# A change to a kernel

A Trainium2 kernel in raw Bass. Each change is traced through the code before it is run; then its result is given, and at the end why.

## The inputs

From the reference program:

~~~python
D_MODEL = 1024
BATCH = 1
SEQ = 512
DEPTH = 1
DEC_BATCH = 8
DEC_SEQ = 1
PAST_LEN = 2048
PAGE_SIZE = 128
MLA_HEADS = 8
MLA_NOPE = 64
MLA_ROPE = 32
MLA_V = 64
MLA_Q_RANK = 384
MLA_KV_RANK = 256
MLA_ROW = MLA_KV_RANK + MLA_ROPE
DSA_HEADS = 8
DSA_KV_HEADS = 2
DSA_HEAD_DIM = 64
DSA_GROUP = DSA_HEADS // DSA_KV_HEADS
IDX_HEADS = 8
IDX_DIM = 64
TOPK_MAX = 256
D_MIX = MLA_HEADS * MLA_V + DSA_HEADS * DSA_HEAD_DIM
N_BUCKETS = 32
MAX_DISTANCE = 128
ROPE_THETA = 10000.0
D_FF = ((8 * D_MODEL + 3 * 256 - 1) // (3 * 256)) * 256
Q_BLOCK = 128
EPS = 1e-6
IN_SPLITS = (MLA_Q_RANK, MLA_KV_RANK, MLA_ROPE,
             DSA_HEADS * DSA_HEAD_DIM, DSA_KV_HEADS * DSA_HEAD_DIM, DSA_KV_HEADS * DSA_HEAD_DIM,
             IDX_HEADS * IDX_DIM, IDX_DIM, IDX_HEADS)
D_IN = sum(IN_SPLITS)
MLA_SCALE = (MLA_NOPE + MLA_ROPE) ** -0.5
DSA_SCALE = DSA_HEAD_DIM ** -0.5
IDX_SCALE = (IDX_DIM * IDX_HEADS) ** -0.5
kernel_name = 'hymba_mla_dsa_adaln_decode_step'
~~~

The reference program's inputs, by name, type and shape:

~~~text
x_prompt: float32 [1, 512, 1024]
x_sample: float32 [8, 1, 1024]
c_prompt: float32 [1, 1024]
c_sample: float32 [8, 1024]
cache_mla: float32 [1, 160, 128, 288]
cache_kv: float32 [1, 160, 128, 2, 2, 64]
cache_idx: float32 [1, 160, 128, 64]
page_table: int32 [8, 16]
rel_bias: float32 [32, 8]
w_ada: float32 [1, 1024, 6144]
b_ada: float32 [1, 6144]
g_norm_mix: float32 [1, 1024]
g_norm_ffn: float32 [1, 1024]
w_in: float32 [1, 1024, 2024]
g_q_lat: float32 [1, 384]
w_uq: float32 [1, 384, 8, 96]
g_kv_lat: float32 [1, 256]
w_ukv: float32 [1, 256, 8, 128]
g_mla_q_nope: float32 [1, 64]
g_mla_q_rope: float32 [1, 32]
g_mla_k_nope: float32 [1, 64]
g_mla_k_rope: float32 [1, 32]
g_dsa_q: float32 [1, 64]
g_dsa_k: float32 [1, 64]
g_out: float32 [1, 1024]
w_out: float32 [1, 1024, 1024]
w_ffn_in: float32 [1, 1024, 5632]
w_ffn_out: float32 [1, 2816, 1024]
~~~

## The kernel

This version passes the check below. Parts that the changes do not touch are left out, as marked.

~~~python
from contextlib import ExitStack
import numpy as np
import concourse.bass as bass
from concourse import mybir
F32 = mybir.dt.float32
F32R = mybir.dt.float32r
I32 = mybir.dt.int32
ALU = mybir.AluOpType
ACT = mybir.ActivationFunctionType
AXX = mybir.AxisListType.X
RMAX = bass.bass_isa.ReduceOp.max
RADD = bass.bass_isa.ReduceOp.add
D, SEQ, NB, PAST, PAGE = 1024, 512, 8, 2048, 128
NPG = PAST // PAGE
H, NOPE, ROPE, VD = 8, 64, 32, 64
# ... lines 16 to 23 left out
T = SEQ + NB
HT = T // 2
KD = D // 128
# ... lines 27 to 33 left out
G_MIX, G_FFN, G_OUT, G_QL, G_KVL, G_Q, G_KN, G_KR, G_DQ, G_DK, N_GAIN = 0, 8, 16, 24, 27, 29, 30, 30, 31, 32, 33
def shape_constants():
    f = np.float32
    mats = np.zeros((6, 128, 128), f)
    mats[0] = np.eye(128)
    mats[1] = np.eye(128)[::-1]
    mats[2] = 1.0
    mats[3, :64, :64] = mats[3, 64:, 64:] = 1.0
    mats[4, :64, :64] = 1.0 / NOPE
    mats[4, 64:96, 64:96] = 1.0 / ROPE
    half = ROPE // 2
    for j in range(half):
        mats[5, 64 + half + j, 64 + j] = -1.0
        mats[5, 64 + j, 64 + half + j] = 1.0
# ... lines 48 to 66 left out
    sel = np.zeros((128, 192), f)
    sel[rows, ((rows // 8) % 2) * 32 + rows // 16] = 1.0
    sel[rows, 64 + rows % 8] = 1.0
    r64 = np.arange(64)
    sel[r64, 72 + r64 // 8] = 1.0
    sel[rows, 80] = rows % 8
    sel[rows, 96 + rows % 32] = 1.0
    sel_b = (np.arange(NB)[:, None] == (rows // 16)[None, :]).astype(f)
    return {"k_sel": sel, "k_selb": sel_b, "k_mats": mats.transpose(1, 0, 2).copy(), "k_rope": rope, "k_onehot": onehot,
# ... lines 76 to 86 left out
def build(nc, a, o):
    U = units()
    stack = ExitStack()
    with stack as ctx:
        place = {}
        def sb(name, shape, dt=F32):
            place[name] = (nc.sbuf_base + 31) // 32 * 32
            return ctx.enter_context(nc.sbuf_tensor(name, shape, dt))
# ... lines 95 to 97 left out
        def sem(name):
            if name not in sems:
                sems[name] = ctx.enter_context(nc.semaphore(name))
            return sems[name]
        xT = sb("xT", [128, KD, T])
        hT = sb("hT", [128, KD, T])
        wide = sb("wide", [128, 24, T])
        r1 = sb("r1", [128, 8320])
        qiz = sb("qiz", [128, 8, T])
        wring = sb("wring", [128, 5632])
# ... lines 108 to 112 left out
        tok = sb("tok", [128, 5, 608])
        msk = sb("msk", [128, 1152])
        wukv = sb("wukv", [128, 2, H * 128])
        rope = sb("rope", [QK, 2, T])
        mats = sb("mats", [128, 6, 128])
        modT = sb("modT", [128, 48, 9])
        amod = sb("amod", [128, 2, 8, 9])
        gT = sb("gT", [128, N_GAIN + 48])
# ... lines 121 to 124 left out
        psV = ctx.enter_context(nc.psum_tensor("psV", [128, 2, 2, 512], F32))
        ident, flip, ones = mats[:, 0, :], mats[:, 1, :], mats[:, 2, :]
        block64, block96, rot96 = mats[:, 3, :], mats[0:QK, 4, 0:QK], mats[0:QK, 5, 0:QK]
        qcat, kcat, qz = wide[:, 0:8, :], wide[:, 8:16, :], wide[:, 16:24, :]
        wflat = wide[:].rearrange("p a t -> p (a t)")
        xtok = hT[:].rearrange("p a t -> p (a t)")[:, 0:4096].rearrange("p (t d) -> p t d", t=4)
        xs9 = qiz[:].rearrange("p a t -> p (a t)")
        xsam, cin, csil, gin = xs9[0:8, 0:1024], xs9[0:9, 1024:2048], xs9[0:9, 2048:3072], xs9[0:N_GAIN + 48, 3072:3200]
        cT = r1[:, 8000:8256].rearrange("p (k c) -> p k c", k=8)
        apart = [wflat[:, 7768 + x * 256:8024 + x * 256] for x in range(2)]
        strip_sum = lambda: sel[:, 96:105]
        bT = gT[:, N_GAIN:N_GAIN + 48]
        sqx = r1[:, 0:KD * T].rearrange("p (k t) -> p k t", k=KD)
        sq = r1[:, 0:4 * T].rearrange("p (k t) -> p k t", k=4)
        raw = r1[:, 4 * T:6 * T].rearrange("p (k t) -> p k t", k=2)
        sd = r1[:, 8 * T:10 * T].rearrange("p (k t) -> p k t", k=2)
        wuq = r1[:, 10 * T:10 * T + 2304].rearrange("p (k n) -> p k n", k=3)
        qlatT = wflat[:, 8 * T:11 * T].rearrange("p (k t) -> p k t", k=3)
        rtmp = r1[:, 6 * T:7 * T]
# ... lines 144 to 146 left out
        A_SS = nA; nA += 1
# ... lines 148 to 192 left out
        rb = r1[:, 0:1024].rearrange("p (s n) -> p s n", s=2)
        vm = r1[:, 1024:3072].rearrange("p (t n) -> p t n", t=4)
        sS = r1[:, 3072:4608].rearrange("p (s n) -> p s n", s=3)
        sP = r1[:, 4608:6144].rearrange("p (s n) -> p s n", s=3)
        sPT = r1[:, 6144:7680].rearrange("p (s n) -> p s n", s=3)
        ohn, g8, rbias = r1[0:32, 3072:3456], r1[0:8, 3456:3840], r1[0:32, 3840:3848]
# ... lines 199 to 201 left out
        trev, toep = wring[:, 0:2048], wring[:, 2050:4098]
        by_sample = lambda x: wring[:, x * 136:(x + 1) * 136].rearrange("p (b s) -> p b s", b=NB)
        sct, key_i, key_hi, key_lo, above, equal, before = (by_sample(x) for x in range(7))
        as_int = lambda w: w.bitcast(I32)
        thr, cand, step_up, counts, room = (wring[:, 952 + 8 * x:960 + 8 * x] for x in range(5))
        ends = wring[:, 992:1008]
        earlier = wring[:, 1008:1136]
        totals = psA[:, 0, 1, :]
        ip = r1[:, 3848:5896].rearrange("p (s n) -> p s n", s=2)
        kiT = r1[:, 0:1024].rearrange("p (s n) -> p s n", s=2)
        irel = r1[:, 6144:7168]
        w1 = r1[:, 7168:8320]
        sel = sb("sel", [128, 192])
# ... lines 215 to 231 left out
        bm64, s64, ohf = r1[0:64, 0:2049], r1[0:64, 2049:4098], r1[0:32, 2049:4098]
        qs8 = r1[0:NB, 3072:3840]
        pgs = wflat[:, 0:9216].rearrange("p (s j n) -> p s j n", s=2, j=NPG)
        kx = [psV[:, x, :, 0:260] for x in range(2)]
        lps = [psA[:, x, 0, :] for x in range(2)]
        krps, ropeps, latp = psA[:, 0, 1, :], psA[:, 1, 1, 0:128], psA[:, 1, 1, 0:256]
        sq2 = [wring[:, 3072 + x * 512:3584 + x * 512] for x in range(2)]
        krow, krT, ropeS = wflat[:, 11264:11776], wring[:, 4096:4608], wring[:, 4608:4736]
# ... lines 240 to 242 left out
        pm32 = [r1[:, 6208 + x * 544:6752 + x * 544].rearrange("p (j h) -> p j h", h=32) for x in range(2)]
# ... lines 244 to 248 left out
        kdT = wring[:, 3072:4096].rearrange("p (s n) -> p s n", s=2)
        ptd = wring[:, 4096:5184].rearrange("p (j r) -> p j r", j=17)
        ptb = wring[:, 5184:5456].rearrange("p (s j h) -> p s j h", s=2, j=17)
        olb = r1[:, 4160:6208].rearrange("p (b r) -> p b r", b=NB)
        olT = wflat[:, 11776:11904].rearrange("p (k r) -> p k r", k=2)
        kvp = [w.rearrange("p (j n) -> p j n", j=NPG) for w in (qflat[:, 0:4096], wflat[:, 0:4096], wflat[:, 4608:8704])]
        V_ORDER = (6, 7, 5, 0, 1, 2, 3, 4)
        V_LOADS = [16 * n for n in (3, 3, 2, 4, 4, 3, 5, 5)]
        od = wflat[0:8, 9728:10752].rearrange("p (b n) -> p b n", b=NB)
        odT = wflat[:, 10752:10816].rearrange("p (b h) -> p b h", b=NB)
# ... lines 259 to 266 left out
        r1_r, wring_r = rounded("r1", [128, 8320]), rounded("wring", [128, 5632])
        hT_r, qiz_r, wide_r = rounded("hT", [128, KD, T]), rounded("qiz", [128, 8, T]), rounded("wide", [128, 24, T])
        wide_flat_r = wide_r[:].rearrange("p a t -> p (a t)")
        tok_r, wukv_r = rounded("tok", [128, 5 * 608]), rounded("wukv", [128, 2 * H * 128])
# ... lines 271 to 275 left out
        msk_r = rounded("msk", [128, 1152])
        winraw = [wring[:, s * 1024:(s + 1) * 1024] for s in range(4)]
        winlow = [wring_r[:, s * 1024:(s + 1) * 1024] for s in range(4)]
        winhigh = [wring_r[:, 4096:5120], msk_r[:, 0:1024]]
        wraw = [wring[:, s * 1024:(s + 1) * 1024] for s in range(SPLIT)]
        wlow = [wring_r[:, s * 1024:(s + 1) * 1024] for s in range(SPLIT)]
        whigh = [r1_r[:, 5200 + s * 1024:6224 + s * 1024] for s in range(3)] + [wring_r[:, 4096:5120]]
        WD = KF // 2 * 128
        draw = [wring[:, s * WD:(s + 1) * WD] for s in range(SPLIT)]
        dlow = [wring_r[:, s * WD:(s + 1) * WD] for s in range(SPLIT)]
        qizflat_r = qiz_r[:].rearrange("p a t -> p (a t)")
        dhigh = [qizflat_r[:, 0:WD], qizflat_r[:, WD:2 * WD], r1_r[:, 5200:5200 + WD], r1_r[:, 5200 + WD:5200 + 2 * WD]]
        xhigh, xlow = qiz_r, hT_r
        alow = wide_r
        ahigh = ([r1_r[:, k * T:(k + 1) * T] for k in range(8)] + [wide_r[:, 22 + k, :] for k in range(2)] +
                 [tok_r[:, k * T:(k + 1) * T] for k in range(5)] + [wukv_r[:, k * T:(k + 1) * T] for k in range(3)] +
                 [latT_r[:, k, :] for k in range(2)] + [kT_r[:], vT_r[:]])
        pieces = lambda w: w.rearrange("p (k n) -> p k n", n=128)
        sa = lambda n: psA[:, n % 2]
# ... lines 295 to 303 stand in the diff
        kr_spread, tokens_stored = sem("kr_spread"), sem("tokens_stored")
        sq_written = sem("sq_written")
        idx_acc, bias_loaded, bias_out, trev_loaded, toep_done = sem("idx_acc"), sem("bias_loaded"), sem("bias_out"), sem("trev_loaded"), sem("toep_done")
        mask_done, stats_ready, exp_done, p_ready, pv_done, o_free = (sem(x) for x in ("mask_done", "stats_ready", "exp_done", "p_ready", "pv_done", "o_free"))
        mixed, sq2_written, x_new, h2_scaled, h2_done = (sem(x) for x in ("mixed", "sq2_written", "x_new", "h2_scaled", "h2_done"))
        y_stored = [sem(f"y_stored{s}") for s in range(2)]
        ptab_loaded, qs_gained, w1_ready, irel_ready, wz_ready, pn_ready = (sem(x) for x in (
            "ptab_loaded", "qs_gained", "w1_ready", "irel_ready", "wz_ready", "pn_ready"))
        far_loaded, mask_out, mask_back, top_done, bm_ready = (sem(x) for x in ("far_loaded", "mask_out", "mask_back", "top_done", "bm_ready"))
        idx_pages = [sem(f"idx_pages{x}") for x in range(2)]
        mla_pages = [sem(f"mla_pages{x}") for x in range(2)]
        kv_rows = [sem(f"kv_rows{x}") for x in range(3)]
        lat_turned, lat_high, lat_split, kx_full, kx_squared, kx_dotted, page_sums, ss_ready = (sem(x) for x in (
            "lat_turned", "lat_high", "lat_split", "kx_full", "kx_squared", "kx_dotted", "page_sums", "ss_ready"))
        kr_packed, kr_turned, kr_taken, rope_full, rope_taken, rope_read = (sem(x) for x in (
            "kr_packed", "kr_turned", "kr_taken", "rope_full", "rope_taken", "rope_read"))
        aq_rounded, aq_done, qrope_zero, qrope_done, tab_high, tab_done, tab_q, ssn_ready, ssn_root = (sem(x) for x in (
            "aq_rounded", "aq_done", "qrope_zero", "qrope_done", "tab_high", "tab_done", "tab_q", "ssn_ready", "ssn_root"))
        smax, gmax, shifted, p_exp, psum_ready, gsum, pm_ready = (sem(x) for x in ("smax", "gmax", "shifted", "p_exp", "psum_ready", "gsum", "pm_ready"))
        lat_pv, lat_out, s64_ready, p64_exp, p64_ready, ptb_ready, d_pv, d_out = (sem(x) for x in (
            "lat_pv", "lat_out", "s64_ready", "p64_exp", "p64_ready", "ptb_ready", "d_pv", "d_out"))
        rows_ready = sem("rows_ready")
        new_score, new_in, cnt_ready, cnt_total = (sem(x) for x in ("new_score", "new_in", "cnt_ready", "cnt_total"))
        totals_read = sem("totals_read")
        STEPS = 32
        mix_s, neg_set, new_sums = sem("mix_s"), sem("neg_set"), sem("new_sums")
        tail_w = [sem(f"tail_w{s}") for s in range(4)]
        down_w = [sem(f"down_w{s}") for s in range(4)]
        down_used, w_high, w_split, x_high, x_split, a_high, a_split = (sem(x) for x in ("down_used", "w_high", "w_split", "x_high", "x_split", "a_high", "a_split"))
        in_high, in_split, h_high, h_split = (sem(x) for x in ("in_high", "in_split", "h_high", "h_split"))
        normed = [i for i in range(len(U)) if kind(U[i][0]) in NORMED]
        roped = [i for i in range(len(U)) if kind(U[i][0]) in ROPED]
        UI = {U[i][0]: i for i in range(len(U))}
        def gain_col(name, t):
            k = kind(name)
# ... lines 339 to 370 stand in the diff
            sp.dma_start(selb[:], a["k_selb"]).then_inc(const_loaded, 16)
            sp.dma_start(onlyc[:], a["k_only"]).then_inc(const_loaded, 16)
            for r in range(8):
                sp.dma_start(ptab[r:128:8, :], bass.AP(a["page_table"].tensor, 0, [[1, NPG], [NPG, NB]]),
# ... lines 375 to 381 stand in the diff
                name = U[i][0]
                k = kind(name)
                j = int(name[-1]) if name[-1].isdigit() else 0
                if k == "q":
                    parts = [(0, C_Q + j * 64, 64), (64, C_Q + (j + 4) * 64, 64)]
                elif k == "kidx":
                    parts = [(0, C_KI, 64), (64, C_KI, 64)]
                elif k == "widx":
                    parts = [(0, C_WI, 8), (8, 0, 120)]
                else:
                    c = {"qlat": t * 128, "v": C_V, "kvlat": C_KV + t * 128, "krope": C_KR - 64, "k": C_K,
                         "qi": C_QI + j * 128}[k]
                    parts = [(0, c, 128)]
# ... lines 395 to 405 stand in the diff
            sp.dma_start(rbias, a["rel_bias"]).then_inc(bias_loaded, 16)
            sp.wait_ge(v_free, V_BIAS + 1)
            sp.dma_start(bias_rows, g8).then_inc(bias_out, 16)
            sp.wait_ge(bias_out, 16)
            sp.dma_start(trev.rearrange("p (h n) -> p h n", h=H),
                         bass.AP(bias_rows.tensor, 0, [[1, 128], [384, 8], [1, 256]])).then_inc(trev_loaded, 16)
            sp_decode(sp)
            sp_tail(sp)
        class Link:
            def __init__(self, v):
                self.v, self.n = v, 0
            def __call__(self, ins):
                self.n += 1
                ins.then_inc(dve_chain, 1)
                self.v.wait_ge(dve_chain, self.n)
        def sp_decode(sp):
            sp.wait_ge(new_score, 1)
            sp.dma_start(sct[127:128, :, NPG:NPG + 1], small[0:NB, 32:33], allow_slow_non_contiguous=True).then_inc(new_in, 16)
            sp.wait_ge(top_done, 1)
# ... lines 425 to 470 left out
                sp.wait_ge(a_free, A_Y + t + 1)
                dst = o["y_p"][0, t * 128:(t + 1) * 128, :] if t < 4 else o["y_s"][:, 0, :]
                sp.dma_start(dst, yt[0:w, t % 2, :]).then_inc(y_stored[t % 2], 16)
            sp.wait_ge(y_stored[0], 48)
            sp.wait_ge(y_stored[1], 32)
        def win_count(n):
            c = 0
            for m in range(n % 4, n + 1, 4):
                k = kind(U[win_tiles[m][0]][0])
                c += 4 if k in ("q", "kidx", "widx") else 2
            return 16 * c
        def pe_program(pe):
            def sumsq(job, src, need, count):
                if job >= 2:
                    pe.wait_ge(a_free, job - 1)
                pe.wait_ge(need, count)
                for hf in range(2):
                    for k in range(KD):
# ... lines 489 to 495 stand in the diff
                out = sa(n).rearrange("p b n -> p (b n)")
                if j < 4:
                    for k in range(KD):
                        mm = pe.transpose(out[:, k * 128:(k + 1) * 128], xtok[:, j, k * 128:(k + 1) * 128], ident)
                elif j == 4:
                    for k in range(KD):
                        mm = pe.transpose(out[:, k * 8:k * 8 + 8], xsam[:, k * 128:(k + 1) * 128], ident[0:8, 0:8])
                elif j == 5:
                    pe.wait_ge(c_silu, 1)
# ... lines 505 to 518 stand in the diff
                mm.then_inc(ada_full, 1)
            def ada_turn(c):
                if c == 0:
                    pe.wait_ge(const_loaded, 16)
                pe.wait_ge(ada_part, c + 1)
                for x in range(2):
# ... lines 525 to 535 stand in the diff
                if i < len(U):
                    name, nt, rows = U[i]
                    k = kind(name)
                    j = int(name[-1]) if name[-1].isdigit() else 0
                    for t in range(nt):
                        n = A_proj[i][t]
                        pe.wait_ge(a_free, n - 1)
                        if i < 15:
                            pe.wait_ge(in_split, wn + 1)
                            high, low = pieces(winhigh[wn % 2]), pieces(winlow[wn % 4])
                            wn += 1
                            for kk in range(KD):
                                if wn == 1:
                                    pe.wait_ge(h_split, kk + 2)
                                for w, x in ((high, hT_hi), (high, hT_lo), (low, hT_hi)):
                                    for hf in range(2):
                                        mm = pe.matmul(sa(n)[:, hf, 0:HT], w[:, kk, :], x[:, kk, hf * HT:(hf + 1) * HT],
                                                       start=(kk == 0 and w is high and x is hT_hi), stop=(kk == KD - 1 and w is low),
                                                       skip_group_check=True)
# ... lines 555 to 559 left out
                        else:
                            pe.wait_ge(norm_done, normed.index(UI["kvlat"]) + 1)
                            src, nk = latT, 2
                            lhs = lambda kk: wukv[:, kk, j * 128:j * 128 + 64]
# ... lines 564 to 625 left out
            for t in range(4):
                n = A_VM + t
                pe.wait_ge(a_free, n - 1)
                for k in range(2):
                    mm = pe.matmul(sa(n)[:, 0, :], latT[:, k, t * 128:(t + 1) * 128],
                                   wukv[:, k, :].rearrange("p (h d) -> p h d", h=H)[:, :, 64:128], start=(k == 0), stop=(k == 1))
# ... lines 632 to 645 left out
            for h in range(H):
                mm = pe.transpose(sa(n)[0:NB, h // 4, (h % 4) * QK:(h % 4 + 1) * QK], qcat[0:QK, h, SEQ:T], ident[0:QK, 0:QK])
            mm.then_inc(a_full, 1)
            for k in range(2):
                pe.wait_ge(a_free, A_UT + k - 1)
                out = sa(A_UT + k).rearrange("p b n -> p (b n)")
                for h in range(H):
                    mm = pe.transpose(out[:, h * 128:(h + 1) * 128], wukv[:, k, h * 128:(h + 1) * 128], ident)
                mm.then_inc(a_full, 1)
            n = A_AQ
            pe.wait_ge(a_free, n)
            for k in range(2):
                for h in range(H):
                    c = (k * 8 + h) * 8
                    mm = pe.matmul(sa(n)[:, 0, c:c + 8], ukT[:, k, h * 128:(h + 1) * 128], qcat[0:64, h, SEQ:T], start=True, stop=True,
                                   skip_group_check=True)
            mm.then_inc(a_full, 1)
            pe.wait_ge(v_free, V_KN - 1)
            for k in range(2):
                mm = pe.matmul(sv(V_KN)[0:NB, 0, :], latT[:, k, SEQ:T],
                               wukv[:, k, :].rearrange("p (h d) -> p h d", h=H)[:, :, 0:64], start=(k == 0), stop=(k == 1))
            mm.then_inc(v_full, 1)
            pe.wait_ge(const_loaded, 80)
            pe.wait_ge(v_free, V_WC - 1)
            pe.matmul(sv(V_WC)[:, 0, 0:8], selb[:], wtok[0:NB, 4, :], start=True, stop=True).then_inc(v_full, 1)
            pe.wait_ge(v_free, V_WC)
            pe.wait_ge(pn_ready, 1)
            for h in range(H):
                mm = pe.matmul(sv(V_WC + 1)[0:NB, 0, h:h + 1], irel[:, h * 8:h * 8 + 8], ones[:, 0:1], start=True, stop=True,
                               skip_group_check=True)
            mm.then_inc(v_full, 1)
            pe.wait_ge(w1_ready, 5)
            def idx_product(n):
                b, g = divmod(n, 2)
                pe.wait_ge(a_free, A_IP + n + 1)
                return pe.matmul(sv(V_IS)[:, g, :], w1[:, b * 128:(b + 1) * 128], kiT[:, n % 2, :], start=(b == 0), stop=(b == 7),
                                 skip_group_check=True)
            for x in range(17):
                if x < 16:
                    b, g = divmod(x, 2)
                    pe.wait_ge(idx_pages[b % 2], 16 * (b // 2 + 1))
                    pe.wait_ge(a_free, A_IP + x - 1)
                    for y in range(4):
                        c = g * 512 + y * 128
                        mm = pe.transpose(sa(A_IP + x)[:, 0, y * 128:(y + 1) * 128], ip[:, b % 2, c:c + 128], ident)
# ... lines 691 to 704 left out
            for u in range(-1, NA + 2):
# ... lines 706 to 722 left out
                if u >= 2:
# ... lines 724 to 728 left out
                    for kt in range(qt + 1):
                        vv = vm[:, kt, h * 64:(h + 1) * 64] if g == 0 else tok[:, kt, 416 + (h // 4) * 64:480 + (h // 4) * 64]
                        mm = pe.matmul(psV[p0:p0 + 64, pair % 2, 1, 0:128], vv, sPT[:, (u - 2) % 3, kt * 128:(kt + 1) * 128],
# ... lines 732 to 738 left out
        def pe_decode(pe):
# ... lines 740 to 782 left out
            def weigh(b):
                pe.wait_ge(pm_ready, b + 1)
                pe.wait_ge(rope_taken, min(b + 2, NB))
                for j in range(NPG + 1):
                    rows = pgs[:, b % 2, j, 0:KVR] if j < NPG else tok[:, 4, 0:KVR]
# ... lines 788 to 811 left out
            for k in range(2):
                for b in range(NB):
                    c = k * 64 + b * 8
                    mm = pe.matmul(sa(n)[:, 0, c:c + 8], olb[:, b, k * 128:(k + 1) * 128], sel[:, 64:72], start=True, stop=True,
# ... lines 816 to 819 left out
            for h in range(H):
                for k in range(2):
                    mm = pe.matmul(sv(V_OV)[(h % 2) * 64:(h % 2) * 64 + 64, 0, (h // 2) * 8:(h // 2) * 8 + 8],
                                   wukv[:, k, h * 128 + 64:(h + 1) * 128], olT[:, k, :].rearrange("p (b h) -> p h b", b=NB)[:, h, :],
# ... lines 824 to 871 left out
            for t in range(NB):
# ... lines 873 to 877 left out
                for j in range(NPG):
                    pe.matmul(psV[0:8, par, 1, 0:128], ptb[:, par, j, :], kvp[t % 3][:, j, 128:256], start=(j == 0), stop=False, skip_group_check=True)
                pe.matmul(psV[0:8, par, 1, 0:128], ptb[0:NB, par, NPG, :], tok[0:NB, 4, 416:544], start=False, stop=True,
# ... lines 881 to 887 left out
        def pe_tail(pe):
            for g in range(2):
# ... lines 890 to 892 left out
                for hf in range(2):
                    for k in range(4):
                        mm = pe.matmul(sa(n)[:, hf, 0:HT], ones, sqx[:, 4 * g + k, hf * HT:(hf + 1) * HT], start=(k == 0), stop=(k == 3))
                mm.then_inc(a_full, 1)
            def passes(low, high, src, out, k0=0, nk=KD, last=KD, need=None):
# ... lines 898 to 918 left out
            for hf in range(2):
                for k in range(KD):
                    mm = pe.matmul(sa(n)[:, hf, 0:HT], ones, sqx[:, k, hf * HT:(hf + 1) * HT], start=(k == 0), stop=(k == KD - 1))
# ... lines 922 to 943 left out
                        pe.wait_ge(v_free, i * 2 + (V_DN + m - 1))
                    passes(pieces(dlow[s]), pieces(dhigh[s]), down, sv(V_DN + m), half * (KF // 2), KF // 2, KF,
                           need if m == 0 else None).then_inc((down_used, v_full)[half], 1)
            down_turn(0, (a_split, 1, 0))
            with pe.Fori(1, 4) as i:
                down_turn(i)
            pe.wait_ge(x_new, 16)
            for t in range(5):
                n, w = A_Y + t, (128 if t < 4 else NB)
                pe.wait_ge(a_free, n - 1)
                out = sa(n).rearrange("p b n -> p (b n)")
                for k in range(KD):
                    mm = pe.transpose(out[0:w, k * 128:(k + 1) * 128], xT[:, k, t * 128:t * 128 + w], ident)
                mm.then_inc(a_full, 1)
        SQ, s = {}, 0
        for i in normed:
            SQ[i] = s
            s += U[i][1]
# ... lines 962 to 968 stand in the diff
                act.wait_ge(a_full, n + 1)
                src = sa(n).rearrange("p b n -> p (b n)")
                if j < 4:
                    dst, src = xT[:, :, j * 128:(j + 1) * 128], src.rearrange("p (k n) -> p k n", k=KD)
                elif j == 4:
                    dst, src = xT[:, :, SEQ:T], src[:, 0:64].rearrange("p (k n) -> p k n", k=KD)
                elif j == 5:
                    dst, src = cT[:, :, 0:9], src[:, 0:72].rearrange("p (k n) -> p k n", k=KD)
                else:
                    dst, src = gT[:], src[:, 0:N_GAIN + 48]
                A(dst, src, ACT.Identity).then_inc(a_free, 1)
            act.wait_ge(a_free, A_XT[4] + 1)
            for k in range(KD):
                A(sqx[:, k, :], xT[:, k, :], ACT.Square).then_inc(sq_written, 1)
            act.wait_ge(eps_set, 1)
            act.wait_ge(a_full, A_SS + 1)
            A(halves(sd[:, 0, :]), sa(A_SS)[:, :, 0:HT], ACT.Sqrt, scale=1.0 / D, bias=epsc[:]).then_inc(a_free, 1)
            act.wait_ge(hT_done, 1)
            A(hT_hi[:, :, SEQ:T], hT[:, :, SEQ:T], ACT.Identity).then_inc(h_high, 1)
            for k in range(KD):
                act.wait_ge(hT_scaled, k + 1)
                A(hT_hi[:, k, 0:SEQ], hT[:, k, 0:SEQ], ACT.Identity, bias=modT[:, k, 0:1]).then_inc(h_high, 1)
            act.wait_ge(zeroed, 2)
            def win_high(n):
                act.wait_ge(win_w[n % 4], win_count(n))
                if n >= 2:
                    pi, pt = win_tiles[n - 2]
                    act.wait_ge(a_full, A_proj[pi][pt] + 1)
                A(winhigh[n % 2], winraw[n % 4], ACT.Identity).then_inc(in_high, 1)
            win_high(0)
            win_high(1)
            wn = 0
            for i in range(len(U) + 1):
                if i < len(U):
                    name, nt, rows = U[i]
                    k = kind(name)
# ... lines 1005 to 1015 stand in the diff
                            m = normed.index(i)
                            if k == "qlat":
                                dst = qlatT[:, t, :]
                            elif k == "kvlat":
                                dst = latT[:, t, :]
                            else:
                                if m >= 2:
                                    act.wait_ge(norm_done, m - 1)
                                dst = raw[0:rows, m % 2, :]
                            A(halves(dst), src, ACT.Identity).then_inc(a_free, 1)
                        elif k == "qi":
                            A(halves(qiz[0:64, 2 * j, :]), src[0:64], ACT.Identity)
                            A(halves(qiz[64:128, 2 * j + 1, :]), src[64:128], ACT.Identity).then_inc(a_free, 1)
                        else:
                            dst = {"v": vT[:], "kidx": kidxT[:], "widx": widxT}[k]
                            A(halves(dst), src, ACT.Identity).then_inc(a_free, 1)
                if i - 1 in A_norm:
                    name, nt, rows = U[i - 1]
# ... lines 1034 to 1041 left out
            for t in range(5):
# ... lines 1043 to 1045 left out
                A(tok[0:w, t, 0:256], sa(n)[0:w, 0, 0:256], ACT.Identity)
                A(tok[0:w, t, 256:288], sa(n)[0:w, 0, 256 + 64:256 + 96], ACT.Identity)
                A(tok[0:w, t, 288:608], sa(n)[0:w, 1, 0:320], ACT.Identity).then_inc(a_free, 1)
# ... lines 1049 to 1079 left out
            for u in range(NA + 2):
# ... lines 1081 to 1094 left out
                if u >= 3 and u % 2 == 1:
# ... lines 1096 to 1098 left out
                    A(mixT[:, 4 * g + h // 2, qt * 128:(qt + 1) * 128], psV[:, pair % 2, 1, 0:128], ACT.Identity).then_inc(o_free, 1)
            act_decode(act)
            act_tail(act)
        def act_decode(act):
# ... lines 1103 to 1176 left out
            for t, b in enumerate(V_ORDER):
                act.wait_ge(d_pv, t + 1)
                A(od[:, b, :], psV[0:8, t % 2, 1, 0:128], ACT.Identity).then_inc(d_out, 1)
            act.wait_ge(a_full, A_OD + 1)
            A(odT.rearrange("p b h -> p (b h)"), sa(A_OD)[:, 0, 0:64], ACT.Identity).then_inc(a_free, 1)
        def act_tail(act):
# ... lines 1183 to 1185 left out
            for k in range(KD):
                A(sqx[:, k, :], mixT[:, k, :], ACT.Square).then_inc(sq2_written, 1)
# ... lines 1188 to 1191 left out
            for k in range(KD):
                A(sqx[:, k, :], xT[:, k, :], ACT.Square).then_inc(sq2_written, 1)
            act.wait_ge(a_full, A_SS2 + 1)
            A(halves(sd[:, 0, :]), sa(A_SS2)[:, :, 0:HT], ACT.Sqrt, scale=1.0 / D, bias=epsc[:]).then_inc(a_free, 1)
            for k in range(KD):
# ... lines 1197 to 1210 left out
                    act.wait_ge(y_stored[t % 2], 16 * (t // 2))
                A(yt[0:w, t % 2, :], sa(n)[0:w].rearrange("p b n -> p (b n)"), ACT.Identity).then_inc(a_free, 1)
        def dve_program(v):
            link = Link(v)
            v.memset(gin, 0.0)
            v.memset(epsc[:], EPS).then_inc(eps_set, 1)
            v.memset(cT, 0.0).then_inc(c_zeroed, 1)
            def ada_sums(c):
                v.wait_ge(ada_full, c + 1)
                v.tensor_copy(apart[c % 2], psV[:, 1, c % 2, 0:256]).then_inc(ada_part, 1)
            def ada_bias(c):
                v.wait_ge(ada_sum, c + 1)
                v.tensor_tensor(modT[:, 2 * c:2 * c + 2, :], psV[:, 1, c % 2, 256:274].rearrange("p (m c) -> p m c", m=2),
                                bT[:, 2 * c:2 * c + 2].unsqueeze(2).broadcast_to([128, 2, 9]), ALU.add).then_inc(ada_done, 1)
            def mod_gain(w, sc, done):
                v.wait_ge(ada_done, done)
                link(v.scalar_tensor_tensor(amod[:, w], modT[:, sc:sc + 8, :], 1.0,
                                            gT[:, w * 8:w * 8 + 8].unsqueeze(2).broadcast_to([128, 8, 9]), ALU.add, ALU.mult))
# ... lines 1229 to 1239 stand in the diff
            v.wait_ge(zeroed, 2)
            def win_low(n):
                v.wait_ge(in_high, n + 1)
                v.tensor_tensor(winlow[n % 4], winraw[n % 4], winhigh[n % 2].bitcast(F32), ALU.subtract).then_inc(in_split, 1)
            win_low(0)
            wn = 0
            for i in range(len(U) + 2):
                if i < 15:
                    for t in range(U[i][1]):
                        wn += 1
                        if wn < len(win_tiles):
                            win_low(wn)
                        if 3 <= wn <= 18:
                            ada_sums(wn + 5)
                        if 4 <= wn <= 18:
                            ada_bias(wn + 4)
                if i == 14:
                    ada_bias(23)
# ... lines 1258 to 1315 left out
            v.memset(qrope[:], 0.0).then_inc(qrope_zero, 1)
            v.wait_ge(qrope_zero, 1)
            v.wait_ge(rope_done, len(roped))
            for x in range(4):
                ins = v.tensor_copy(qrope[32 * x:32 * x + 32].rearrange("p b (s h) -> p s h b", s=4)[:, x], qcat[64:96, :, SEQ:T])
            ins.then_inc(qrope_done, 1)
            v.wait_ge(ptab_loaded, 128)
            v.tensor_scalar(rows_of[:], ptab[:], 8.0, sel[:, 80:81], ALU.mult, ALU.add).then_inc(rows_ready, 1)
            link(v.memset(w1, 0.0))
            v.memset(ptd[:, NPG, :], 0.0)
            v.wait_ge(norm_done, len(normed))
            v.tensor_scalar(qcat[0:64, :, SEQ:T], qcat[0:64, :, SEQ:T], gT[0:64, G_KN:G_KN + 1], None, ALU.mult).then_inc(qs_gained, 1)
            w1v = w1.rearrange("p (b x) -> p b x", x=144)
            for p0, c in ((0, 0), (64, 8)):
                for odd in range(2):
                    v.tensor_copy(w1v[p0:p0 + 64, :, c + odd:c + 8:2],
                                  qiz[odd * 64:odd * 64 + 64, odd:8:2, SEQ:T].rearrange("p h b -> p b h")).then_inc(w1_ready, 1)
            link(v.tensor_copy(qd[:].rearrange("p (b h) -> p b h", b=NB), qz[:, :, SEQ:T].rearrange("p h b -> p b h")))
            link(v.memset(qdz[:], 0.0))
            v.tensor_copy(qdz[:].rearrange("p (b x) -> p b x", x=72)[:, :, 0:8], qd[:].rearrange("p (b h) -> p b h", b=NB)).then_inc(w1_ready, 1)
            v.wait_ge(v_full, V_KN + 1)
            v.tensor_copy(knew, sv(V_KN)[0:NB, 0, :]).then_inc(v_free, 1)
            v.wait_ge(const_loaded, 80)
            v.wait_ge(v_full, V_WC + 1)
            v.tensor_tensor_reduce(small[:, 0:8], sv(V_WC)[:, 0, 0:8], sel[:, 64:72], 1.0, 0.0, ALU.mult, ALU.add,
                                   small[:, 8:9]).then_inc(v_free, 1)
            v.wait_ge(v_free, V_WC + 1)
            v.tensor_scalar(wz[:], sel[:, 0:64], small[:, 8:9], None, ALU.mult).then_inc(wz_ready, 1)
            v.tensor_tensor(irel[:, 0:64].rearrange("p (h b) -> p h b", h=H), qiz[:, :, SEQ:T],
                            kidxT[:, SEQ:T].unsqueeze(1).broadcast_to([128, H, NB]), ALU.mult).then_inc(pn_ready, 1)
            v.wait_ge(v_full, V_WC + 2)
            v.tensor_scalar(small[0:NB, 16:24], sv(V_WC + 1)[0:NB, 0, 0:8], 0.0, None, ALU.max).then_inc(v_free, 1)
            v.wait_ge(v_free, V_WC + 2)
            link(v.tensor_tensor_reduce(small[0:NB, 24:32], small[0:NB, 16:24], wtok[0:NB, 4, :], 1.0, 0.0, ALU.mult, ALU.add,
                                        small[0:NB, 32:33]))
            v.memset(sct[:, :, NPG:NPG + 1], TAKEN).then_inc(new_score, 1)
            v.wait_ge(new_sums, 1)
            v.tensor_reduce(ssnew[:], heads(pnsq), AXX, ALU.add).then_inc(ssn_ready, 1)
            v.wait_ge(a_free, A_QS + 1)
            q8 = heads(qs8)
            link(v.tensor_tensor(newp, heads(knew), q8[:, :, 0:NOPE], ALU.mult))
            link(v.tensor_reduce(snew, newp, AXX, ALU.add))
            link(v.tensor_tensor(newp[:, :, 0:ROPE], tok[0:NB, 4, KVR:ROW].unsqueeze(1).broadcast_to([NB, H, ROPE]), q8[:, :, NOPE:QK], ALU.mult))
            link(v.tensor_reduce(rnew, newp[:, :, 0:ROPE], AXX, ALU.add))
            v.wait_ge(ssn_root, 1)
# ... lines 1361 to 1466 left out
        def dve_decode(v, link):
            G = NB * NPG
            def table(x):
                w = wukv[:].rearrange("p k (h d) -> p (k h) d", h=H)[:, :, 0:NOPE].rearrange("p (g h) d -> p g h d", g=4)
# ... lines 1471 to 1545 left out
            v.tensor_tensor_reduce(small[0:64, 0:8], sv(V_SN)[0:64, 0, 0:8], sel[0:64, 72:80], 1.0, 0.0, ALU.mult, ALU.add,
# ... lines 1547 to 1554 left out
            v.tensor_scalar(small[0:64, 0:8], sel[0:64, 72:80], s64[:, PAST:PAST + 1], None, ALU.mult).then_inc(p64_ready, 1)
# ... lines 1556 to 1636 left out
        def modulate(v, link, w):
            v.wait_ge(a_free, (A_SS, A_SS2)[w] + 1)
# ... lines 1639 to 1649 left out
            for k in range(KD + 1):
                if k < KD:
# ... lines 1652 to 1657 left out
        def pool_program(g):
            g.memset(tok[:, 4, :], 0.0).then_inc(zeroed, 1)
# ... lines 1660 to 1662 left out
            for t in range(5):
# ... lines 1664 to 1670 left out
                for (c0, c1), dst in zip(((0, 288), (288, 544), (544, 608)), outs):
                    g.dma_start(dst, tok[0:w, t, c0:c1]).then_inc(tokens_stored, 16)
# ... lines 1673 to 1734 left out
_INS = ["x_prompt", "x_sample", "c_prompt", "c_sample", "cache_mla", "cache_kv", "cache_idx", "page_table",
        "rel_bias", "w_ada", "b_ada", "g_norm_mix", "g_norm_ffn", "w_in", "g_q_lat", "w_uq", "g_kv_lat", "w_ukv",
# ... lines 1737 to 1752 left out
~~~

## The check

Each version is built for the chip and then run in the instruction-level simulator with its race detector on. The run must end, and the outputs must be finite and agree with the reference within bounds. A version can fail by a data race, a semaphore race, a deadlock, NaN or inf, wrong values, a read of memory that it has not written, or a refusal by the build. The simulator fills memory that was never written with NaN and refuses most reads of bytes that still belong to an earlier tile. The race detector takes semaphore waits and drains, with what follows from them, as order. Queue order serves between TensorE's matmuls and transposes, except in the row-tile case below; on another engine it does not order a compute instruction's write after an earlier compute instruction's read, whatever the distance. It also counts as data races, when nothing orders them, two engines on one PSUM bank and 32-partition quadrant, reads included; two matmuls from different row tiles of one tiling mode into one bank and quadrant; and two Pool instructions in which different Q7 cores both read or both write the same 16 partitions, the cores being counted from each operand's start partition. A wait on an engine's compute instruction covers its earlier compute instructions. Most reads of SBUF or PSUM bytes last written under another tensor's name are refused, padding included.

## Change 1, to the kernel above

~~~diff
--- before.py
+++ after.py
@@ -295,9 +295,12 @@
         sv = lambda n: psV[:, n % 2]
         a_full, a_free, v_full, v_free = sem("a_full"), sem("a_free"), sem("v_full"), sem("v_free")
         in_loaded, const_loaded, wres_loaded = sem("in_loaded"), sem("const_loaded"), sem("wres_loaded")
+        gain_loaded = sem("gain_loaded")
         ada_full, ada_part, ada_sum, ada_done, c_zeroed, ada_first = (sem(x) for x in ("ada_full", "ada_part", "ada_sum", "ada_done", "c_zeroed", "ada_first"))
-        ada_w = [sem(f"ada_w{s}") for s in range(4)]
-        aslot = lambda s: (wflat[:, 5720:7768], tok[:].rearrange("p a n -> p (a n)")[:, 0:2048])[s].rearrange("p (k n) -> p k n", k=KD)
+        ada_w = [sem(f"ada_w{s}") for s in range(8)]
+        ada_at = [wring[:, 0:2048], wring[:, 2048:4096], wflat[:, 0:2048], wflat[:, 2048:4096], r1[:, 5200:7248],
+                  wukv[:].rearrange("p k n -> p (k n)"), wflat[:, 5720:7768], tok[:].rearrange("p a n -> p (a n)")[:, 0:2048]]
+        aslot = lambda c: ada_at[c if c < 8 else 6 + c % 2].rearrange("p (k n) -> p k n", k=KD)
         win_w = [sem(f"win_w{s}") for s in range(4)]
         c_silu, eps_set, amod_done, hT_scaled, hT_done = sem("c_silu"), sem("eps_set"), sem("amod_done"), sem("hT_scaled"), sem("hT_done")
         zeroed, norm_done, rope_done, dve_chain, act_chain = sem("zeroed"), sem("norm_done"), sem("rope_done"), sem("dve_chain"), sem("act_chain")
@@ -339,32 +342,33 @@
             c = {"qlat": G_QL + t, "kvlat": G_KVL + t, "krope": G_KR, "q": G_DQ, "k": G_DK, "qc": G_Q, "kn": G_KN}[k]
             return c
         def sp_program(sp):
+            sp.dma_start(mats[:], a["k_mats"]).then_inc(in_loaded, 16)
             for t in range(4):
                 sp.dma_start(xtok[:, t, :], a["x_prompt"][0, t * 128:(t + 1) * 128, :]).then_inc(in_loaded, 16)
             sp.dma_start(xsam, a["x_sample"][:, 0, :]).then_inc(in_loaded, 16)
             sp.dma_start(cin[0:1, :], a["c_prompt"]).then_inc(in_loaded, 16)
             sp.dma_start(cin[1:9, :], a["c_sample"]).then_inc(in_loaded, 16)
+            wada = a["w_ada"][0].rearrange("(k p) n -> p k n", p=128)
+            def ada_load(c):
+                if c >= 8:
+                    sp.wait_ge(ada_full, c - 1)
+                sp.dma_start(aslot(c), wada[:, :, c * 256:(c + 1) * 256]).then_inc(ada_w[c if c < 8 else 6 + c % 2], 16)
+            ada_load(0)
+            ada_load(1)
             sp.wait_ge(eps_set, 1)
             row = lambda name: a[name].rearrange("l (k n) -> (l k) n", n=128)
             for c, name, n in ((G_MIX, "g_norm_mix", 8), (G_FFN, "g_norm_ffn", 8), (G_OUT, "g_out", 8),
                                (G_QL, "g_q_lat", 3), (G_KVL, "g_kv_lat", 2)):
-                sp.dma_start(gin[c:c + n, :], row(name)).then_inc(in_loaded, 16)
+                sp.dma_start(gin[c:c + n, :], row(name)).then_inc(gain_loaded, 16)
             for c, o0, name in ((G_Q, 0, "g_mla_q_nope"), (G_Q, 64, "g_mla_q_rope"), (G_KN, 0, "g_mla_k_nope"),
                                 (G_KN, 64, "g_mla_k_rope"), (G_DQ, 0, "g_dsa_q"), (G_DQ, 64, "g_dsa_q"),
                                 (G_DK, 0, "g_dsa_k"), (G_DK, 64, "g_dsa_k")):
                 n = a[name].shape[1]
-                sp.dma_start(gin[c:c + 1, o0:o0 + n], a[name]).then_inc(in_loaded, 16)
-            sp.dma_start(gin[N_GAIN:N_GAIN + 48, :], row("b_ada")).then_inc(in_loaded, 16)
-            sp.dma_start(mats[:], a["k_mats"]).then_inc(in_loaded, 16)
-            wada = a["w_ada"][0].rearrange("(k p) n -> p k n", p=128)
-            def ada_load(c):
-                if c >= 2:
-                    sp.wait_ge(ada_full, c - 1)
-                sp.dma_start(aslot(c % 2), wada[:, :, c * 256:(c + 1) * 256]).then_inc(ada_w[c % 2], 16)
-            for c in range(2):
-                ada_load(c)
+                sp.dma_start(gin[c:c + 1, o0:o0 + n], a[name]).then_inc(gain_loaded, 16)
+            sp.dma_start(gin[N_GAIN:N_GAIN + 48, :], row("b_ada")).then_inc(gain_loaded, 16)
+            ada_load(2)
             sp.dma_start(sel[:], a["k_sel"]).then_inc(const_loaded, 16)
-            for c in range(2, 8):
+            for c in range(3, 8):
                 ada_load(c)
             sp.dma_start(rope[:], a["k_rope"]).then_inc(const_loaded, 16)
             sp.dma_start(cext[:], a["k_cext"]).then_inc(const_loaded, 16)
@@ -375,7 +379,9 @@
                              allow_slow_non_contiguous=True).then_inc(ptab_loaded, 16)
             win = a["w_in"][0].rearrange("(k p) n -> p k n", p=128)
             for n, (i, t) in enumerate(win_tiles):
-                if n >= 4:
+                if n < 4:
+                    sp.wait_ge(ada_full, n // 2 + 1)
+                else:
                     pi, pt = win_tiles[n - 4]
                     sp.wait_ge(a_full, A_proj[pi][pt] + 1)
                 dst = wring[:, (n % 4) * 1024:(n % 4 + 1) * 1024].rearrange("p (k n) -> p k n", k=KD)
@@ -395,11 +401,13 @@
                 for d0, c0, w in parts:
                     for kk in range(0, KD, 4):
                         sp.dma_start(dst[:, kk:kk + 4, d0:d0 + w], win[:, kk:kk + 4, c0:c0 + w]).then_inc(win_w[n % 4], 16)
-                if n == 3:
+                if n == 5:
                     sp.dma_start(wuq, a["w_uq"][0].rearrange("(k p) h d -> p k (h d)", p=128)).then_inc(wres_loaded, 16)
                     sp.dma_start(wukv[:], a["w_ukv"][0].rearrange("(k p) h d -> p k (h d)", p=128)).then_inc(wres_loaded, 16)
-                if n < 16:
-                    ada_load(8 + n)
+                if n >= 4:
+                    ada_load(n + 4)
+            for c in range(22, 24):
+                ada_load(c)
             sp.wait_ge(norm_done, len(normed))
             sp.wait_ge(a_free, A_WT + 1)
             sp.dma_start(ohn, a["k_onehot"][:, 0:384]).then_inc(bias_loaded, 16)
@@ -489,7 +497,7 @@
                         mm = pe.matmul(sa(job)[:, hf, 0:HT], ones, src[:, k, hf * HT:(hf + 1) * HT],
                                        start=(k == 0), stop=(k == KD - 1))
                 mm.then_inc(a_full, 1)
-            pe.wait_ge(in_loaded, 16 * 22)
+            pe.wait_ge(in_loaded, 16 * 8)
             for j, n in enumerate(A_XT):
                 if n >= 2:
                     pe.wait_ge(a_free, n - 1)
@@ -505,14 +513,15 @@
                     for k in range(KD):
                         mm = pe.transpose(out[:, k * 9:k * 9 + 9], csil[:, k * 128:(k + 1) * 128], ident[0:9, 0:9])
                 else:
+                    pe.wait_ge(gain_loaded, 16 * 14)
                     mm = pe.transpose(out[:, 0:N_GAIN + 48], gin, ident[0:N_GAIN + 48, 0:N_GAIN + 48])
                 mm.then_inc(a_full, 1)
             pe.wait_ge(a_free, A_XT[5] + 1)
             def ada_chunk(c):
-                pe.wait_ge(ada_w[c % 2], 16 * (c // 2 + 1))
+                pe.wait_ge(ada_w[c if c < 8 else 6 + c % 2], 16 if c < 8 else 16 * (c // 2 - 2))
                 if c >= 2:
                     pe.wait_ge(ada_done, c - 1)
-                w, out = aslot(c % 2), psV[:, 1, c % 2, 0:256]
+                w, out = aslot(c), psV[:, 1, c % 2, 0:256]
                 for k in range(KD):
                     q = 32 * (k % 4)
                     mm = pe.matmul(out[q:q + 32], cT[:, k, :], w[:, k, :], start=(k < 4), stop=(k >= 4), skip_group_check=True)
@@ -525,11 +534,12 @@
                     mm = pe.matmul(psV[:, 1, c % 2, 256 + x * 9:265 + x * 9], apart[c % 2][:, x * 128:(x + 1) * 128], strip_sum(),
                                    start=True, stop=True, skip_group_check=True)
                 mm.then_inc(ada_sum, 1)
-            sumsq(A_SS, sqx, sq_written, 8)
             for c in range(8):
                 ada_chunk(c)
                 if c >= 1:
                     ada_turn(c - 1)
+                if c == 4:
+                    sumsq(A_SS, sqx, sq_written, 8)
             ada_turn(7)
             wn = 0
             for i in range(len(U) + 2):
@@ -962,7 +972,7 @@
         widxT = r1[0:8, 7 * T:8 * T]
         def act_program(act):
             A = nc.scalar.activation
-            act.wait_ge(in_loaded, 16 * 22)
+            act.wait_ge(in_loaded, 16 * 8)
             act.wait_ge(c_zeroed, 1)
             A(csil, cin, ACT.Silu).then_inc(c_silu, 1)
             for j, n in enumerate(A_XT):
@@ -1005,11 +1015,11 @@
                     j = int(name[-1]) if name[-1].isdigit() else 0
                     for t in range(nt):
                         n = A_proj[i][t]
-                        act.wait_ge(a_full, n + 1)
                         if i < 15:
                             wn += 1
                             if 2 <= wn < len(win_tiles):
                                 win_high(wn)
+                        act.wait_ge(a_full, n + 1)
                         src = sa(n)[0:rows, :, 0:HT]
                         if k in NORMED:
                             A(halves(sq[0:rows, (SQ[i] + t) % 4, :]), src, ACT.Square)
@@ -1229,11 +1239,11 @@
             v.wait_ge(a_free, A_XT[6] + 1)
             for c in range(8):
                 ada_sums(c)
-                if c == 1:
+                if c >= 1:
+                    ada_bias(c - 1)
+                if c == 6:
                     v.wait_ge(a_free, A_SS + 1)
                     link(v.reciprocal(sd[:, 0, :], sd[:, 0, :]))
-                if c >= 1:
-                    ada_bias(c - 1)
             ada_bias(7)
             mod_gain(0, 8, 8)
             modulate(v, link, 0)
~~~

### Trace

1. The hunks in order.
   - Semaphores: adds `gain_loaded`; `ada_w` grows from 4 to 8; `aslot` now picks among eight places in wring, wflat, r1, wukv and tok.
   - `sp_program`: mats first, chunk loads 0 and 1 before `eps_set`, gains on `gain_loaded`, load 2, then sel, then loads 3 to 7, then rope and the other constants. The wait in `ada_load` applies only for c >= 8.
   - Input-weight loads: n < 4 waits `ada_full`; wuq and wukv move to n == 5; `ada_load(n + 4)` runs from n = 4; loads 22 and 23 follow.
   - PE: `in_loaded` falls to 16 * 8, a `gain_loaded` wait appears, chunk counts change, `sumsq` moves after chunk 4.
   - ACT: `in_loaded` falls to 16 * 8; `win_high` moves ahead of the `a_full` wait.
   - DVE: the reciprocal moves to c == 6, after `ada_bias`.

2. Counts of the split load semaphore. `in_loaded` takes mats 1, xtok 4, xsam 1 and cin 2, so 8 DMAs and 128. `gain_loaded` takes 5 + 8 + 1 = 14. Both waits ask for every DMA on their semaphore, so the mixing of completions is harmless. gin is zeroed before the increment of `eps_set`, and the gain DMAs still follow that wait.

3. Places of the eight first chunks. Each is 2048 columns. wring 0:2048 and 2048:4096, wflat 0:2048 and 2048:4096, r1 5200:7248, wukv 2 x 1024, wflat 5720:7768, tok 0:2048. With T = 520, sqx is r1 0:4160, sd is 4160:5200 and cT is 8000:8256, so slot 4 is disjoint. Pool's `g.memset(tok[:, 4, :], 0.0)` begins at column 2432, past slot 7. `apart` begins at wflat 7768, at the end of slot 6. These loads do not overlap printed early writes.

4. Does an input-weight load overwrite a chunk still being read? Tiles 0 and 1 cover wring 0:2048 and wait `ada_full` >= 1; tiles 2 and 3 cover 2048:4096 and wait >= 2. Chunk 0 and chunk 1 have then been read. For wuq in r1 5200:7504 and wukv, n = 5 comes after `sp.wait_ge(a_full, A_proj[pi][pt] + 1)` for tile 1. PE projects tile 1 only after all eight chunks, so chunks 4 and 5 are finished. These are closed.

5. Chunk counts from 8 on. Slot 6 holds chunks 6, 8, ..., 22, slot 7 holds 7, 9, ..., 23. For c = 8 the wait is 16 * (4 - 2) = 32, the second load. For c = 23 it is 16 * 9 = 144, the ninth load. Load 8 waits `ada_full` >= 7, so chunk 6 is read; load 10 waits >= 9, so the slot's semaphore cannot run ahead of the wait for chunk 8. The tiles number 18, so n runs 4 to 17 and loads 8 to 21, with 22 and 23 after. No count is missing.

6. Could the new order deadlock? Win tile n waits for `a_full` of tile n - 4, and DVE handles chunk wn + 5 from wn = 3. Chunk 8 needs SP at n = 4, which waits on tile 0 only. At n = 17 load 21 waits `ada_full` >= 20, chunk 19, at wn = 14. On PE, chunk 5 after `sumsq` waits `ada_done` >= 4, which DVE gives at its c = 4 trip. DVE's wait on `A_SS` at c = 6 follows `ada_bias(5)`, while PE issued `sumsq` after chunk 4, so no cycle closes. The PE lines for later chunks are partly left out.

7. ACT's moved `win_high(wn)` waits `a_full` for tile wn - 2, the tile before the one about to be evacuated. It needs the load of tile wn, which depends on `a_full` of tile wn - 4, already given. `winhigh[wn % 2]` was last read by that finished tile. No cycle and no overwrite arises.

8. PSUM. Chunk c and its turn use bank `psV[:, 1, c % 2]`; chunk c waits `ada_done` >= c - 1, so DVE has finished with chunk c - 2 in that bank. `sumsq` writes psA. Its move leaves the banks separate.

9. The removed wait in `ada_load`. Formerly loads 2 to 7 came after sel and waited `ada_full` from 1 up to 6; the rope DMA followed load 7. `ada_full` of 6 is chunk 5, which PE issues after `ada_turn(0)`. What did that protect? PE in `ada_turn(0)` executes `pe.wait_ge(const_loaded, 16)`, meaning sel has landed, since `strip_sum()` reads sel. So rope's increment on the same semaphore could not start before that wait had passed.

10. Now the sequence is `sp.dma_start(sel[:], a["k_sel"]).then_inc(const_loaded, 16)`, then `for c in range(3, 8): ada_load(c)`, all with c < 8 and hence no wait, then `sp.dma_start(rope[:], a["k_rope"]).then_inc(const_loaded, 16)`, then cext, selb and onlyc, also on `const_loaded`. Is there another wait between? The lines after `eps_set` up to rope hold none. The first SP wait after the constants in print is `ada_full` at n = 0.

11. Is the order of SP's queue enough? The Trainium skill, DMA: Bandwidth & Descriptors, says completion is not FIFO per issuing engine, and that two DMAs in flight on one semaphore can let a wait pass before the first has fully landed. Here 16 can come from sel, from rope, or from a mixture, while PE waits for exactly 16. PE reaches that wait after chunk 1 and `ada_part` 1, and neither orders it against rope's increment. PE's read of sel then has no sure order after sel's DMA.

12. Does a different line restore the order? `const_loaded` 80 is waited on by PE and DVE much later, all five DMAs, which is sound. `ada_w` uses other semaphores. Nothing printed ties PE's first `const_loaded` wait to sel alone, and nothing makes rope wait for PE.

13. Weighing. Slot reuse, counts, PSUM banks and the order of waits close in the printed lines. The remaining fault is the wait for 16 on `const_loaded`, which sel and the later constant DMAs can meet together, on every schedule as far as ordering goes. The forecast is a semaphore race, reported ahead of the data race on sel that follows from it.

Verdict before the run: it fails with a semaphore race (chance of passing: 24 in 100).

### Result

The version failed with a semaphore race.

~~~text
SemaphoreRace: PE (I-426) waits for semaphore $105 const_loaded >= 16, which can be met by SP (I-89) (incremented it to 16) and also by SP (I-98) (incremented it to 80): on hardware the wait may pass after either.
~~~

## Trying a fix

Steps 9 to 11 found it: PE's `const_loaded` wait for 16 in `ada_turn(0)` is met by sel (I-89) or by I-98, likely onlyc, whose increment makes 80. A wait for 16 before rope orders all four later increments after sel's and keeps the total of 80.

~~~diff
--- before.py
+++ after.py
@@ -371,4 +371,5 @@
             for c in range(3, 8):
                 ada_load(c)
+            sp.wait_ge(const_loaded, 16)
             sp.dma_start(rope[:], a["k_rope"]).then_inc(const_loaded, 16)
             sp.dma_start(cext[:], a["k_cext"]).then_inc(const_loaded, 16)
~~~

Only sel can meet the new SP wait, and the other four increments follow it, so PE's wait for 16 has one source. Sel's DMA depends on no later work, so the wait cannot deadlock; loads 0 to 7 are already issued. The 80 counts stay. The remaining risk is a fault hidden by the first, chiefly in left-out code that uses the new chunk places. The printed counts and reuse waits favour a pass. Chance of passing: 85 in 100.

The patched version passed the check.

The run confirms that the one new wait clears the semaphore race with all eight early loads kept; the patched version was not run on a chip. It cures the fault: rope and everything SP issues after it now follow sel's landing. `sp.wait_ge(ada_full, 3)` at the same place should also serve, since chunk 2 follows `ada_turn(0)`; that was not run. No hunk was tested alone.

## Why change 1 failed

The rule comes from the message, and the Trainium skill's DMA: Bandwidth & Descriptors supports it: a wait must not be one that different increments can meet.

Before the change, loads 4 to 7 waited for `ada_full` 3 to 6, and PE's third chunk comes after `ada_turn(0)`, so rope's increment followed PE's wait.

A chip would be exposed too (not run): `strip_sum()` could read sel before it lands.

The trace in hindsight. Steps 9 to 11 decided it: the removed waits, the unbroken issue of the constants, and the shared count.

Step 6, "which waits on tile 0 only", is false: load 8 at n = 4 also executes `sp.wait_ge(ada_full, c - 1)`, which is 7. No cycle follows, since chunk 6 needs nothing from that load.

Step 11, "PE reaches that wait after chunk 1 and `ada_part` 1", is false: in `ada_turn(0)` the `const_loaded` wait stands before `pe.wait_ge(ada_part, c + 1)`. The conclusion stands, as neither place orders the wait against rope's increment.

The data race on sel in step 13 would be the consequence of this wait; the patched version shows none. Its pass also leaves no checker fault in the slot, PSUM and deadlock doubts, including the left-out PE lines that step 6 admitted.

To carry over. When a change drops waits between DMA issues, list every later increment on each semaphore that has a wait below its final total, and check that something still holds those increments back until that wait has passed, or until the increments that it counts have landed.
